# A change to a kernel

A Trainium2 kernel in Tile. Each change is traced through the code before it is run; then its result is given, and at the end why.

## The inputs

From the reference program:

~~~python
D_MODEL = 1024
BATCH = 1
SEQ = 512
DEPTH = 1
MIX_WIDTH = D_MODEL
GDN_HEAD_DIM = 128
GDN_WIDTH = MIX_WIDTH // 2
GDN_HEADS = GDN_WIDTH // GDN_HEAD_DIM
GDN_CONV = 4
GDN_CHUNK = 64
MOBA_HEAD_DIM = 128
MOBA_WIDTH = MIX_WIDTH - GDN_WIDTH
MOBA_HEADS = MOBA_WIDTH // MOBA_HEAD_DIM
MOBA_BLOCK = 256
MOBA_TOPK = 3
MOBA_Q_CHUNK = 16
ROPE_THETA = 500000.0
ROPE_DIMS = MOBA_HEAD_DIM // 4
D_FF = 4 * D_MODEL
PLE_DIM = 256
RMS_EPS = 1e-6
IN_PROJ = 4 * GDN_WIDTH + 2 * GDN_HEADS + 3 * MOBA_WIDTH
IN_SPLITS = (GDN_WIDTH, 2 * GDN_WIDTH, 3 * GDN_WIDTH, 4 * GDN_WIDTH,
             4 * GDN_WIDTH + GDN_HEADS, 4 * GDN_WIDTH + 2 * GDN_HEADS,
             4 * GDN_WIDTH + 2 * GDN_HEADS + MOBA_WIDTH,
             4 * GDN_WIDTH + 2 * GDN_HEADS + 2 * MOBA_WIDTH)
kernel_name = "hybrid_gdn_moba_parallel_block"
_drawn_inputs = setup_inputs
def setup_inputs(seed: int = 0) -> dict:
    key = jax.random.key(seed)
    ks = jax.random.split(key, 18)
    f32 = jnp.float32
    def nrm(k, shape, scale):
        return jax.random.normal(k, shape, f32) * scale
    dt = jnp.exp(jax.random.uniform(ks[5], (DEPTH, GDN_HEADS), f32, math.log(1e-3), math.log(1e-1)))
    return {
        "x": nrm(ks[0], (BATCH, SEQ, D_MODEL), 1.0),
        "p": nrm(ks[1], (DEPTH, BATCH, SEQ, PLE_DIM), 1.0),
        "w_in": nrm(ks[2], (DEPTH, D_MODEL, IN_PROJ), D_MODEL ** -0.5),
        "conv_w": nrm(ks[3], (DEPTH, GDN_CONV, 3 * GDN_WIDTH), GDN_CONV ** -0.5),
        "a_log": jnp.log(jax.random.uniform(ks[4], (DEPTH, GDN_HEADS), f32, 1.0, 16.0)),
        "dt_bias": dt + jnp.log(-jnp.expm1(-dt)),
        "gdn_norm_w": 1.0 + nrm(ks[6], (DEPTH, GDN_HEAD_DIM), 0.02),
        "w_out": nrm(ks[7], (DEPTH, MIX_WIDTH, D_MODEL), MIX_WIDTH ** -0.5),
        "attn_pre_norm": 1.0 + nrm(ks[8], (DEPTH, D_MODEL), 0.02),
        "attn_post_norm": 1.0 + nrm(ks[9], (DEPTH, D_MODEL), 0.02),
        "mlp_pre_norm": 1.0 + nrm(ks[10], (DEPTH, D_MODEL), 0.02),
        "mlp_post_norm": 1.0 + nrm(ks[11], (DEPTH, D_MODEL), 0.02),
        "w_up": nrm(ks[12], (DEPTH, D_MODEL, D_FF), D_MODEL ** -0.5),
        "w_down": nrm(ks[13], (DEPTH, D_FF, D_MODEL), D_FF ** -0.5),
        "w_ple": nrm(ks[14], (DEPTH, PLE_DIM, D_MODEL), PLE_DIM ** -0.5),
        "w_ple_gate": nrm(ks[15], (DEPTH, D_MODEL, D_MODEL), D_MODEL ** -0.5),
    }
def setup_inputs(seed=0):
    import zlib
    import numpy as np
    out = dict(_drawn_inputs(seed))
    spreads = {}
    factors = {'gdn_norm_w': 10.845,
     'attn_post_norm': 10.621,
     'mlp_pre_norm': 14.76,
     'mlp_post_norm': 18.533}
    for name, (base, spread) in spreads.items():
        noise = np.random.default_rng([zlib.crc32(name.encode()), seed]).standard_normal(out[name].shape)
        drawn = base * np.exp(spread * noise) if base else spread * noise
        out[name] = __import__('jax').numpy.asarray(drawn.astype(out[name].dtype))
    for name, factor in factors.items():
        out[name] = (out[name] * factor).astype(out[name].dtype)
    return out
~~~

## The kernel

This version passes the check below.

~~~python
from contextlib import ExitStack
import numpy as np
import concourse.bass as bass
import concourse.tile as tile
from concourse import mybir
from concourse._compat import with_exitstack
F32 = mybir.dt.float32
F32R = mybir.dt.float32r
AF = mybir.ActivationFunctionType
ALU = mybir.AluOpType
AX = mybir.AxisListType.X
P = 128
T = 512
NT = T // P
D = 1024
KT = D // P
H = 4
DH = 128
FF = 4096
PLE = 256
EPS = 1e-6
ATT_SCALE = DH ** -0.5
C_Z = 1536
C_BA = 2048
C_MV = 2056
C_MQ = 2568
C_MK = 3080
BLK = 32
LVL = (32, 64)
K_ID = 0
K_TRI = 128
K_ONE = 256
K_LVL = 384
K_NEG = K_LVL + len(LVL) * 128
K_NGT = K_NEG + 128
K_END = K_NGT + 128
def constants():
    r = np.arange(P)
    c = np.zeros((P, K_END), np.float32)
    c[:, K_ID:K_ID + P] = np.eye(P)
    c[:, K_TRI:K_TRI + P] = r[:, None] <= r[None, :]
    c[:, K_ONE:K_ONE + P] = 1.0
    low = lambda s: (r[:, None] // (2 * s) == r[None, :] // (2 * s)) & (r[:, None] // s % 2 == 1) & (r[None, :] // s % 2 == 0)
    for i, s in enumerate(LVL):
        c[:, K_LVL + i * P:K_LVL + (i + 1) * P] = low(s)
    c[:, K_NEG:K_NEG + P] = np.where(r[None, :] > r[:, None], -3.0e38, 0.0)
    c[:, K_NGT:K_NGT + P] = np.where(r[None, :] < r[:, None], -3.0e38, 0.0)
    return c
def rope():
    inv = np.float32(500000.0) ** (-np.arange(16, dtype=np.float32) * np.float32(2.0 / 32))
    ang = np.arange(T, dtype=np.float32)[None, :] * inv[:, None].astype(np.float32)
    cos, sin = np.cos(ang), np.sin(ang)
    return np.concatenate([np.tile(np.concatenate([cos, cos]), (H, 1)), np.tile(np.concatenate([-sin, sin]), (H, 1))], 1)
@with_exitstack
def hybrid_layer(ctx: ExitStack, tc: tile.TileContext, x, p, w_in, w_out, w_up, w_down, w_ple, w_gate,
                 norms, small, consts, rot, out):
    nc = tc.nc
    PS = bass.MemoryType.PSUM
    cp = ctx.enter_context(tc.tile_pool(name="cp", bufs=1))
    wp = ctx.enter_context(tc.tile_pool(name="wp", bufs=1))
    act = ctx.enter_context(tc.tile_pool(name="act", bufs=1))
    ph2 = ExitStack()
    ps = ctx.enter_context(tc.tile_pool(name="ps", bufs=1, space=PS))
    def pmm(name):
        return ps.tile([P, 512], F32, tag="mm", bufs=2, name=name)
    def ptr(name):
        return ps.tile([P, 512], F32, tag="tr", bufs=2, name=name)
    def plv(name):
        return ps.tile([P, 512], F32, tag="lv", bufs=2, name=name)
    def pmo(name):
        return ps.tile([P, 512], F32, tag="mo", bufs=2, name=name)
    turn_no = [0]
    def pany(name):
        turn_no[0] += 1
        return (pmm, plv, pmo)[turn_no[0] % 3](name)
    def j4(ap):
        return ap.rearrange("p (j c) -> p j c", j=4)
    def bc(ap):
        return ap[:, None, :].to_broadcast([P, 4, ap.shape[-1]])
    def col(ap):
        return ap[:, :, None].to_broadcast([P, ap.shape[1], P])
    ph1 = ExitStack()
    e = ph1.enter_context(tc.tile_pool(name="e", bufs=1))
    kc = cp.tile([P, K_END], F32, name="kc")
    sm = cp.tile([P, 57], F32, name="sm")
    nw0 = e.tile([P, D], F32, name="nw0")
    x_h = [e.tile([P, D], F32, tag="x", bufs=4, name=f"x{t}") for t in range(NT)]
    load_x = lambda t: nc.sync.dma_start(x_h[t], x[t * P:(t + 1) * P, :])
    p_in = e.tile([P, NT, PLE], F32, name="p_in")
    nc.sync.dma_start(kc[:, K_ID:K_ID + P], consts[:, K_ID:K_ID + P])
    nc.sync.dma_start(p_in, p.rearrange("(t q) c -> q t c", q=P))
    warm = cp.tile([P, 1], F32, name="warm")
    nc.vector.memset(warm, 0.0)
    nc.scalar.activation(warm, warm, AF.Square)
    ident = kc[:, K_ID:K_ID + P]
    tri = kc[:, K_TRI:K_TRI + P]
    ones = kc[:, K_ONE:K_ONE + P]
    lvl = [kc[:, K_LVL + i * P:K_LVL + (i + 1) * P] for i in range(len(LVL))]
    neg = kc[:, K_NEG:K_NEG + P]
    ngt = kc[:, K_NGT:K_NGT + P]
    conv_w = sm[:, 0:48].rearrange("p (f i) -> p f i", i=4)
    gnorm = sm[:, 48:49]
    alog = sm[:, 49:53]
    dtb = sm[:, 53:57]
    half = cp.tile([P, 16], F32, name="half")
    nc.gpsimd.memset(half, -0.5)
    root = cp.tile([P, 4], F32, name="root")
    nc.gpsimd.memset(root, 0.5)
    def rsqrt(dst, ss, scale, n, eps=EPS):
        nc.gpsimd.tensor_scalar(dst, ss, scale, eps, op0=ALU.mult, op1=ALU.add)
        nc.gpsimd.tensor_tensor(dst, dst, half[:, :n], op=ALU.pow)
    more, loads = None, []
    def load_w(src, k0, nk, cols, name):
        n = nk * cols
        raw = wp.tile([P, 1040], F32, tag="raw", bufs=3, name=f"{name}_r")
        own = more and len(loads) % 8 > 3
        loads.append(name)
        hi = (more if own else wp).tile([P, 1040], F32R, tag="hi", bufs=4, name=f"{name}_h")
        lo = (more if own else wp).tile([P, 1040], F32R, tag="lo", bufs=4, name=f"{name}_l")
        nc.sync.dma_start(raw[:, :n].rearrange("p (k c) -> p k c", k=nk),
                          src[k0 * P:(k0 + nk) * P, :].rearrange("(k p) c -> p k c", p=P))
        nc.scalar.copy(hi[:, :n], raw[:, :n])
        nc.vector.tensor_sub(lo[:, :n], raw[:, :n], hi[:, :n].bitcast(F32))
        return (hi[:, :n].rearrange("p (k c) -> p k c", k=nk), lo[:, :n].rearrange("p (k c) -> p k c", k=nk))
    def load_chunk(src, cols, name, nk=KT):
        per = min(nk, 1024 // cols if cols <= 512 else 2)
        got = []
        for k0 in range(0, nk, per):
            hi, lo = load_w(src, k0, per, cols, f"{name}_{k0}")
            got += [(hi[:, i, :], lo[:, i, :]) for i in range(per)]
        return got
    def load_rows(src, name, order):
        got = {}
        for k0 in order:
            hi, lo = load_w(src, k0, 2, 512, f"{name}_{k0}")
            for i in range(2):
                got[k0 + i] = (hi[:, i, :], lo[:, i, :])
        return got
    def mm3(dst, l, r, start, stop, w_right=False):
        nc.tensor.matmul(dst, l[0], r[0], start=start, stop=False)
        ops = [(l[0], r[1]), (l[1], r[0])]
        for i, (a, b) in enumerate(ops[::-1] if w_right else ops):
            nc.tensor.matmul(dst, a, b, start=False, stop=stop and i == 1)
    def split_act(name, tag):
        return (act.tile([P, 512], F32R, tag=tag, bufs=16, name=f"{name}h"),
                act.tile([P, 512], F32R, tag=tag, bufs=16, name=f"{name}l"))
    def split_big(name):
        return (act.tile([P, KT, T], F32R, tag="Ah", bufs=1, name=f"{name}h"),
                act.tile([P, KT, T], F32R, tag="Al", bufs=1, name=f"{name}l"))
    def put_split(dst, src):
        nc.scalar.copy(dst[0], src)
        nc.vector.tensor_sub(dst[1], src, dst[0].bitcast(F32))
    def transpose_in(u, dst, t, name):
        for q in range(2):
            pt = ptr(f"{name}{t}_{q}")
            for i in range(4):
                k = 4 * q + i
                nc.tensor.transpose(pt[:, i * P:(i + 1) * P], u[:, k * P:(k + 1) * P], ident)
            s = (slice(None), slice(4 * q, 4 * q + 4), slice(t * P, (t + 1) * P))
            put_split((dst[0][s], dst[1][s]), j4(pt))
    uT = split_big("uT")
    dr = ctx.enter_context(tc.tile_pool(name="dr", bufs=1, space=bass.MemoryType.DRAM))
    hf = lambda i: slice(i * 512, (i + 1) * 512)
    wl = [load_chunk(w_ple[:, hf(i)], 512, f"wl{i}", nk=2) for i in range(2)]
    load_x(0)
    nc.sync.dma_start(nw0, norms[0:1, :].to_broadcast([P, D]))
    wv = []
    for t in range(NT):
        wv += load_chunk(w_in[t * 256:(t + 1) * 256, C_BA:C_BA + 520], 520, f"wv{t}", nk=2)
        if t == 0:
            load_x(1)
        if t == 1:
            load_x(2)
            load_x(3)
    nc.sync.dma_start(sm, small)
    nc.sync.dma_start(kc[:, P:], consts[:, P:])
    tk = lambda t: slice(t * P, (t + 1) * P)
    ple = dr.tile([2, T, 512], F32, name="ple")
    pT = [e.tile([P, 2, T], F32R, name=n) for n in ("pTh", "pTl")]
    for t in range(NT):
        pt = ptr(f"ppt{t}")
        for k in range(2):
            nc.tensor.transpose(pt[:, tk(k)], p_in[:, t, tk(k)], ident)
        put_split((pT[0][:, :, tk(t)], pT[1][:, :, tk(t)]), pt[:, 0:2 * P].rearrange("p (k c) -> p k c", k=2))
    def embed(i):
        for t in range(NT):
            pt = pany(f"pl{i}_{t}")
            for k in range(2):
                mm3(pt, (pT[0][:, k, tk(t)], pT[1][:, k, tk(t)]), wl[i][k], k == 0, k == 1, True)
            s = e.tile([P, 512], F32, tag="pl", bufs=8, name=f"pls{i}_{t}")
            (nc.vector.tensor_copy if t % 2 else nc.scalar.copy)(s, pt)
            nc.sync.dma_start(ple[i, tk(t), :], s)
    for t in range(NT):
        ss = e.tile([P, 1], F32, tag="s1", bufs=4, name=f"ss{t}")
        u = e.tile([P, D], F32, tag="u", bufs=2, name=f"u{t}")
        nc.scalar.activation(u, x_h[t], AF.Square, accum_out=ss)
        r = e.tile([P, 1], F32, tag="r1", bufs=4, name=f"r{t}")
        rsqrt(r, ss, 1.0 / D, 1)
        nc.vector.scalar_tensor_tensor(u, x_h[t], r, nw0, op0=ALU.mult, op1=ALU.mult)
        transpose_in(u, uT, t, "ut")
    for i in range(2):
        embed(i)
    ph1.close()
    g = ph2.enter_context(tc.tile_pool(name="g", bufs=1, reuse_waits="tile"))
    ba = g.tile([P, NT, 8], F32, name="ba")
    mov = g.tile([P, NT, 512], F32, name="mov")
    for t in range(NT):
        pts = []
        for a in (0, 260):
            pt = pany(f"wv{t}_{a}")
            for k in range(KT):
                mm3(pt[:, :260], (uT[0][:, k, tk(t)], uT[1][:, k, tk(t)]), (wv[k][0][:, a:a + 260], wv[k][1][:, a:a + 260]),
                    k == 0, k == KT - 1, True)
            pts.append(pt)
        nc.vector.tensor_copy(ba[:, t, :], pts[0][:, 0:8])
        nc.scalar.copy(mov[:, t, 0:252], pts[0][:, 8:260])
        nc.scalar.copy(mov[:, t, 252:512], pts[1][:, 0:260])
    n16 = lambda name: g.tile([P, H, NT], F32, name=name)
    beta, gg, e1, e2, zz, pp = (n16(n) for n in ("beta", "gg", "e1", "e2", "zz", "pp"))
    ba_t = ba.rearrange("p t c -> p c t")
    nc.scalar.activation(e1, ba_t[:, 0:4, :], AF.Exp, scale=-1.0)
    nc.vector.tensor_scalar_add(e1, e1, 1.0)
    nc.vector.reciprocal(beta, e1)
    dtb4 = dtb[:, :, None].to_broadcast([P, H, NT])
    nc.vector.tensor_add(gg, ba_t[:, 4:8, :], dtb4)
    nc.vector.scalar_tensor_tensor(e1, gg, -1.0, gg, op0=ALU.mult, op1=ALU.max)
    nc.scalar.activation(e1, e1, AF.Exp, scale=-1.0)
    nc.vector.tensor_scalar_add(e2, e1, 2.0)
    nc.vector.reciprocal(e2, e2)
    nc.vector.tensor_mul(e1, e1, e2)
    nc.vector.tensor_mul(zz, e1, e1)
    nc.vector.tensor_scalar(pp, zz, 1.0 / 17, None, op0=ALU.mult)
    for c in (15, 13, 11, 9, 7, 5, 3, 1):
        nc.vector.scalar_tensor_tensor(pp, pp, 1.0 / c, zz if c > 1 else e1, op0=ALU.add, op1=ALU.mult)
    nc.vector.tensor_scalar(gg, gg, 0.0, 0.5, op0=ALU.max, op1=ALU.mult)
    nc.vector.tensor_add(pp, pp, gg)
    ea = g.tile([P, H], F32, name="ea")
    nc.scalar.activation(ea, alog, AF.Exp)
    nc.vector.tensor_scalar_mul(ea, ea, -2.0)
    gpad = g.tile([P, P], F32, name="gpad")
    nc.gpsimd.memset(gpad, 0.0)
    nc.vector.tensor_mul(gpad[:, 0:16].rearrange("p (h t) -> p h t", h=H), pp, ea[:, :, None].to_broadcast([P, H, NT]))
    def proj_conv(c, h, y):
        f = c * 4 + h
        w = load_chunk(w_in[:, f * P:(f + 1) * P], P, f"w{c}{h}")
        pm = pmm(f"pc{c}{h}")
        for k in range(KT):
            mm3(pm, w[k], (uT[0][:, k, :], uT[1][:, k, :]), k == 0, k == KT - 1)
        nc.scalar.activation(y, pm, AF.Copy, scale=conv_w[:, f, 3:4])
        for i in (1, 2, 3):
            nc.vector.scalar_tensor_tensor(y[:, i:], pm[:, :T - i], conv_w[:, f, 3 - i:4 - i], y[:, i:],
                                           op0=ALU.mult, op1=ALU.add)
        th = g.tile([P, T], F32, tag="F", bufs=3, name=f"th{c}{h}")
        nc.scalar.activation(th, y, AF.Tanh, scale=0.5)
        nc.vector.scalar_tensor_tensor(y, th, 1.0, y, op0=ALU.add, op1=ALU.mult)
    def turned(src, name):
        pt = ptr(name)
        for j in range(4):
            nc.tensor.transpose(pt[:, tk(j)], src[:, tk(j)], ident)
        return pt
    def sumsq(src, dst, name):
        for j in range(4):
            jk = g.tile([P, P], F32, tag="junk", bufs=2, name=f"{name}{j}")
            nc.scalar.activation(jk, src[:, tk(j)], AF.Square, accum_out=dst[:, j:j + 1])
    small4 = lambda name: g.tile([P, 4], F32, name=name)
    XX = [g.tile([P, 16, P], F32, tag="X", bufs=2, name=n) for n in ("XT", "X")]
    for x_ in XX:
        nc.gpsimd.memset(x_, 0.0)
    scr = dr.tile([16, 4, BLK, BLK], F32, name="scr")
    scx = dr.tile([2, 16, 4, BLK, BLK], F32, name="scx")
    gc, gl, eg, dk, neg_eg = (g.tile([P, 16], F32, name=n) for n in ("gc", "gl", "eg", "dk", "neg_eg"))
    hs = lambda h: slice(4 * h, 4 * h + 4)
    E = []
    def decays():
        pg = plv("pgc")
        nc.tensor.matmul(pg[:, 0:P], tri, gpad, start=True, stop=True)
        nc.tensor.matmul(pg[:, P:2 * P], ones, gpad, start=True, stop=True)
        nc.vector.tensor_copy(gc, pg[:, 0:16])
        nc.vector.tensor_copy(gl, pg[:, P:P + 16])
        nc.vector.tensor_sub(dk, gl, gc)
        nc.scalar.activation(dk, dk, AF.Exp)
        nc.scalar.activation(eg, gc, AF.Exp)
        nc.scalar.activation(gl, gl, AF.Exp)
        nc.vector.tensor_scalar_mul(neg_eg, eg, -1.0)
        for h in range(H):
            pG = plv(f"pG{h}")
            for j in range(4):
                nc.tensor.transpose(pG[:, tk(j)], gc[:, 4 * h + j:4 * h + j + 1].to_broadcast([P, P]), ident)
            Eh = act.tile([P, 4, P], F32, tag="B", bufs=16, name=f"E{h}")
            for j in range(4):
                nc.vector.scalar_tensor_tensor(Eh[:, j, :], pG[:, tk(j)], gc[:, 4 * h + j:4 * h + j + 1], ngt,
                                               op0=ALU.subtract, op1=ALU.add)
            nc.scalar.activation(Eh, Eh, AF.Exp)
            E.append(Eh)
    kF, kd, NTt, rho, irt = [], [], [], [], []
    def key_head(h):
        kf = kF[h]
        pkk = plv(f"pkk{h}")
        for j in range(4):
            nc.tensor.matmul(pkk[:, tk(j)], kf[:, tk(j)], kf[:, tk(j)], start=True, stop=True)
        pk = turned(kf, f"ptk{h}")
        ss, rh, ir = (small4(f"{n}{h}") for n in ("ssk", "rho", "irt"))
        sumsq(pk, ss, f"jk{h}")
        nc.vector.tensor_scalar_add(ss, ss, 4 * EPS)
        nc.vector.reciprocal(rh, ss)
        nc.vector.tensor_mul(rh, rh, beta[:, h, :])
        nc.gpsimd.tensor_tensor(ir, ss, root, op=ALU.pow)
        nc.gpsimd.tensor_scalar(ir, ir, 0.5, None, op0=ALU.mult)
        rho.append(rh)
        irt.append(ir)
        nt = act.tile([P, 4, P], F32, tag="B", bufs=16, name=f"NT{h}")
        for j in range(4):
            nc.vector.scalar_tensor_tensor(nt[:, j, :], pkk[:, tk(j)], rh[:, j:j + 1], E[h][:, j, :],
                                           op0=ALU.mult, op1=ALU.mult)
        NTt.append(nt)
        for b in range(4):
            s = slice(b * BLK, (b + 1) * BLK)
            nc.sync.dma_start(scr[hs(h), b].rearrange("j r c -> r j c"), nt[s, :, s])
        kdh = g.tile([P, 4, P], F32, tag="kd", bufs=4, name=f"kd{h}")
        nc.vector.tensor_mul(kdh, j4(pk), col(dk[:, hs(h)]))
        kd.append(kdh)
    for h in range(H):
        kF.append(g.tile([P, T], F32, tag="kF", bufs=4, name=f"kF{h}"))
        proj_conv(1, h, kF[h])
        if h == 1:
            decays()
            key_head(0)
        if h:
            key_head(h)
    M = g.tile([64, 2, BLK, BLK], F32, tag="M", bufs=1, name="M")
    N_, V_ = M[:, 0], M[:, 1]
    flat = lambda ap: ap.rearrange("p r c -> p (r c)")
    nc.gpsimd.memset(flat(V_), 0.0)
    nc.gpsimd.memset(flat(V_)[:, ::BLK + 1], 1.0)
    nc.sync.dma_start(flat(N_), scr.rearrange("u b r c -> (u b) (r c)"))
    for k in range(BLK - 1):
        a, b = k + 1, BLK - 1 - k
        tm = g.tile([64, a, b], F32, tag="tm", bufs=2, name=f"tm{k}")
        nc.vector.tensor_mul(tm, V_[:, :a, k:k + 1].to_broadcast([64, a, b]), N_[:, k:k + 1, a:].to_broadcast([64, a, b]))
        nc.vector.tensor_sub(V_[:, :a, a:], V_[:, :a, a:], tm)
    nc.sync.dma_start(scx[0].rearrange("u b r c -> (u b) (r c)"), flat(V_))
    nc.scalar.copy(N_.rearrange("p r c -> p c r"), V_)
    nc.sync.dma_start(scx[1].rearrange("u b r c -> (u b) (r c)"), flat(N_))
    for i in (1, 0):
        for b in range(4):
            s = slice(b * BLK, (b + 1) * BLK)
            nc.sync.dma_start(XX[i][s, :, s], scx[i, :, b].rearrange("u r c -> r u c"))
    u0, mixT = [], {}
    def gdn_head(h):
        qf = g.tile([P, T], F32, tag="qF", bufs=2, name=f"qF{h}")
        proj_conv(0, h, qf)
        pkq = ptr(f"pkq{h}")
        for j in range(4):
            nc.tensor.matmul(pkq[:, tk(j)], kF[h][:, tk(j)], qf[:, tk(j)], start=True, stop=True)
        at = g.tile([P, 4, P], F32, tag="AT", bufs=2, name=f"AT{h}")
        nc.vector.tensor_mul(at, j4(pkq), E[h])
        pq = turned(qf, f"ptq{h}")
        ss, rq = small4(f"ssq{h}"), small4(f"rq{h}")
        sumsq(pq, ss, f"jq{h}")
        rsqrt(rq, ss, 1.0, 4, 4 * EPS)
        nc.gpsimd.tensor_scalar(rq, rq, ATT_SCALE, None, op0=ALU.mult)
        vf = g.tile([P, T], F32, tag="F", bufs=3, name=f"vF{h}")
        proj_conv(2, h, vf)
        pv = turned(vf, f"pv{h}")
        u = g.tile([P, 4, P], F32, tag="u0", bufs=4, name=f"u{h}")
        nc.vector.tensor_mul(u, j4(pv), col(irt[h]))
        u0.append(u)
        def scan():
            S = None
            for j in range(4):
                n = f"{j}{h}"
                rhs = o = u[:, j, :]
                c1 = slice(4 * h + j, 4 * h + j + 1)
                if j:
                    p1 = plv(f"ks{n}")
                    nc.tensor.matmul(p1[:, 0:P], kF[h][:, tk(j)], S, start=True, stop=True)
                    nc.tensor.matmul(p1[:, P:2 * P], qf[:, tk(j)], S, start=True, stop=True)
                    nc.vector.scalar_tensor_tensor(rhs, p1[:, 0:P], neg_eg[:, c1], rhs, op0=ALU.mult, op1=ALU.add)
                p2 = plv(f"vn{n}")
                nc.tensor.matmul(p2[:, 0:P], XT[:, 4 * h + j, :], rhs, start=True, stop=True)
                vn = g.tile([P, P], F32, tag="vn", bufs=4, name=f"vn{n}_s")
                nc.scalar.activation(vn, p2[:, 0:P], AF.Copy, scale=rho[h][:, j:j + 1])
                if j:
                    nc.scalar.activation(o, p1[:, P:2 * P], AF.Copy, scale=eg[:, c1])
                p3 = plv(f"po{n}")
                if j < 3:
                    nc.tensor.matmul(p3[:, P:2 * P], kd[h][:, j, :], vn, start=True, stop=True)
                nc.tensor.matmul(p3[:, 0:P], at[:, j, :], vn, start=True, stop=True)
                if j < 3:
                    S2 = g.tile([P, P], F32, tag="S", bufs=4, name=f"S{n}")
                    if j:
                        nc.vector.scalar_tensor_tensor(S2, S, gl[:, c1], p3[:, P:2 * P], op0=ALU.mult, op1=ALU.add)
                    else:
                        nc.vector.tensor_copy(S2, p3[:, P:2 * P])
                    S = S2
                if j:
                    nc.vector.tensor_add(o, p3[:, 0:P], o)
                else:
                    nc.scalar.copy(o, p3[:, 0:P])
        def finish():
            s = small4(f"so{h}")
            sumsq(u.rearrange("p j c -> p (j c)"), s, f"jo{h}")
            nc.vector.tensor_mul(s, s, rq)
            nc.vector.tensor_mul(s, s, rq)
            rsqrt(s, s, 1.0 / DH, 4)
            nc.vector.scalar_tensor_tensor(s, s, 0.5, rq, op0=ALU.mult, op1=ALU.mult)
            for j in range(4):
                nc.scalar.activation(u[:, j, :], u[:, j, :], AF.Copy, scale=s[:, j:j + 1])
        return scan, finish
    rope_t = g.tile([P, 2, T], F32, name="rope")
    nc.sync.dma_start(rope_t, rot.rearrange("q (i t) -> q i t", i=2))
    def proj_rot(c0, name):
        dst = [act.tile([P, T], F32, tag="B", bufs=16, name=f"{name}{h}") for h in range(H)]
        a, b = (g.tile([P, T], F32, tag=n, bufs=1, name=f"{name}{n}") for n in ("ra", "rb"))
        for h in range(H):
            r = slice(32 * h, 32 * h + 32)
            w = load_chunk(w_in[:, c0 + h * P:c0 + (h + 1) * P], P, f"w{name}{h}")
            pm = pmm(f"p{name}{h}")
            for k in range(KT):
                mm3(pm, w[k], (uT[0][:, k, :], uT[1][:, k, :]), k == 0, k == KT - 1)
            nc.scalar.copy(dst[h], pm)
            nc.scalar.copy(a[r], pm[r])
            for i in range(2):
                nc.sync.dma_start(b[32 * h + 16 * i:32 * h + 16 * i + 16], a[32 * h + 16 - 16 * i:32 * h + 32 - 16 * i])
        nc.vector.tensor_mul(a, a, rope_t[:, 0])
        nc.vector.tensor_mul(b, b, rope_t[:, 1])
        nc.vector.tensor_add(b, a, b)
        for h in range(H):
            r = slice(32 * h, 32 * h + 32)
            nc.sync.dma_start(dst[h][r], b[r])
        return dst
    mok, moq = proj_rot(C_MK, "mk"), proj_rot(C_MQ, "mq")
    heads = [gdn_head(0)]
    XT, X = XX
    left = lambda ap, n: ap.rearrange("p (a c) -> p a c", c=2 * n)[:, :, 0:n]
    h64 = lambda pt: pt[:, 0:256].rearrange("p (j c) -> p j c", c=64)
    for i, n in enumerate(LVL):
        for h in range(H):
            py = plv(f"py{i}{h}")
            for j in range(4):
                nc.tensor.matmul(h64(py)[:, j, :], NTt[h][:, j, :], left(X[:, 4 * h + j, :], n), start=True, stop=True)
            Y = g.tile([P, 4, 64], F32, tag="Y", bufs=2, name=f"Y{i}{h}")
            mask = left(lvl[i], n)[:, None, :, :].to_broadcast([P, 4, 64 // n, n])
            cut = lambda ap: ap.rearrange("p j (a c) -> p j a c", c=n)
            nc.vector.tensor_mul(cut(Y), cut(h64(py)), mask)
            pw = plv(f"pw{i}{h}")
            if n < 64:
                for j in range(4):
                    nc.tensor.matmul(h64(pw)[:, j, :], XT[:, 4 * h + j, :], Y[:, j, :], start=True, stop=True)
                xl = X[:, hs(h), :].rearrange("p j (a c) -> p j a c", c=2 * n)[:, :, :, 0:n]
                nc.vector.tensor_sub(xl, xl, cut(h64(pw)))
                px = plv(f"px{i}{h}")
                for j in range(4):
                    nc.tensor.transpose(px[:, tk(j)], X[:, 4 * h + j, :], ident)
                nc.scalar.copy(XT[:, hs(h), :], j4(px))
            else:
                pw_ = h64(pw)[0:64]
                for j in range(4):
                    nc.tensor.matmul(pw_[:, j, :], Y[:, j, :], XT[:, 4 * h + j, 64:], start=True, stop=True)
                nc.vector.tensor_sub(XT[0:64, hs(h), 64:], XT[0:64, hs(h), 64:], pw_)
    def moba_head(h):
        PT = g.tile([P, 4, T], F32, tag="M", bufs=1, name=f"PT{h}")
        for i in range(4):
            N = (i + 1) * P
            sc = pmo(f"sc{h}_{i}")
            nc.tensor.matmul(sc[:, :N], moq[h][:, tk(i)], mok[h][:, :N], start=True, stop=True)
            nc.vector.tensor_add(sc[:, tk(i)], sc[:, tk(i)], neg)
            mx = g.tile([P, 1], F32, tag="mx", bufs=3, name=f"mx{h}_{i}")
            nc.vector.reduce_max(mx, sc[:, :N], axis=AX)
            nc.vector.tensor_scalar_mul(mx, mx, -ATT_SCALE)
            pr = g.tile([P, T], F32, tag="pr", bufs=2, name=f"pr{h}_{i}")
            sum_ = g.tile([P, 1], F32, tag="sum", bufs=3, name=f"sum{h}_{i}")
            nc.scalar.activation(pr[:, :N], sc[:, :N], AF.Exp, bias=mx, scale=ATT_SCALE, accum_out=sum_)
            nc.vector.reciprocal(sum_, sum_)
            nc.vector.tensor_scalar(pr[:, :N], pr[:, :N], sum_, None, op0=ALU.mult)
            pt = pmo(f"prt{h}_{i}")
            for j in range(i + 1):
                nc.tensor.transpose(pt[:, tk(j)], pr[:, tk(j)], ident)
            nc.scalar.copy(PT[:, 0:i + 1, tk(i)], pt[:, :N].rearrange("p (j c) -> p j c", c=P))
        po = pmo(f"pav{h}")
        for j in range(4):
            nc.tensor.matmul(po[:, j * P:], mov[:, j, tk(h)], PT[:, j, j * P:], start=j == 0, stop=j == 3)
        mixT[4 + h] = split_act(f"mx{h}", "B")
        put_split(mixT[4 + h], po)
    ends = []
    for h in range(H):
        scan, finish = heads[0] if h == 0 else gdn_head(h)
        scan()
        ends.append(finish)
        moba_head(h)
        if h:
            ends.pop(0)()
    ends.pop(0)()
    for h in range(H):
        w = load_chunk(w_in[:, C_Z + h * P:C_Z + (h + 1) * P], P, f"wz{h}")
        pz = pmm(f"pz{h}")
        for k in range(KT):
            mm3(pz, w[k], (uT[0][:, k, :], uT[1][:, k, :]), k == 0, k == KT - 1)
        z = g.tile([P, T], F32, tag="qF", bufs=2, name=f"z{h}")
        nc.scalar.activation(z, pz, AF.Tanh, scale=0.5)
        nc.vector.scalar_tensor_tensor(z, z, 1.0, pz, op0=ALU.add, op1=ALU.mult)
        pt = turned(u0[h].rearrange("p j c -> p (j c)"), f"pot{h}")
        nc.vector.scalar_tensor_tensor(z, pt, gnorm, z, op0=ALU.mult, op1=ALU.mult)
        m = split_act(f"mg{h}", "B")
        nc.scalar.copy(m[0], z)
        nc.vector.tensor_sub(m[1], z, m[0].bitcast(F32))
        mixT[h] = m
    ph2.close()
    m_ = ctx.enter_context(tc.tile_pool(name="m", bufs=1, reuse_waits="tile"))
    more = ctx.enter_context(tc.tile_pool(name="wp2", bufs=1, reuse_waits="tile"))
    loads.clear()
    nw = []
    for i in (1, 2):
        w_t = m_.tile([P, D], F32, tag="nw", bufs=2, name=f"nw{i}")
        nc.sync.dma_start(w_t, norms[i:i + 1, :].to_broadcast([P, D]))
        nw.append(w_t)
    h_t = [m_.tile([P, D], F32, name=f"h{t}") for t in range(NT)]
    def sum_half(src, dst, name):
        jk = m_.tile([P, 512], F32, tag="njk", bufs=2, name=f"{name}j")
        nc.scalar.activation(jk, src, AF.Square, accum_out=dst)
    def ss_tile(name):
        return m_.tile([P, 2], F32, tag="ns", bufs=10, name=f"{name}s")
    def norm_r(ss, name):
        r = m_.tile([P, 1], F32, tag="nr", bufs=3, name=f"{name}r")
        nc.gpsimd.tensor_add(r, ss[:, 0:1], ss[:, 1:2])
        rsqrt(r, r, 1.0 / D, 1)
        return r
    u2T = split_big("u2T")
    wo = load_rows(w_out[:, hf(0)], "wo0", (4, 6, 0, 2))
    ks = (4, 5, 6, 7, 0, 1, 2, 3)
    def out_proj(pt, t, k):
        mm3(pt, (mixT[k][0][:, tk(t)], mixT[k][1][:, tk(t)]), wo[k], k == ks[0], k == ks[-1])
    po_ss = [ss_tile(f"pn{t}") for t in range(NT)]
    pts = [pany(f"po0{t}") for t in range(NT)]
    for k in ks:
        for t in range(NT):
            out_proj(pts[t], t, k)
    for t in range(NT):
        pt = pts[t]
        nc.vector.tensor_copy(h_t[t][:, hf(0)], pt)
        sum_half(pt, po_ss[t][:, 0:1], f"pn0{t}")
    wo = load_rows(w_out[:, hf(1)], "wo1", (4, 6, 0, 2))
    xrs, r2s = [], []
    EARLY = 4
    w_b = {}
    def load_up(b):
        w_b[b] = load_chunk(w_up[:, tk(b)], P, f"wu{b}")
    for b in range(EARLY):
        load_up(b)
    for t in range(NT):
        xr = m_.tile([P, D], F32, tag="acc", bufs=4, name=f"xr{t}")
        nc.sync.dma_start(xr, x[tk(t), :])
        pt = pany(f"po1{t}")
        for k in ks:
            out_proj(pt, t, k)
            if t > 1 and k == ks[1]:
                transpose_in(xrs[t - 2], u2T, t - 2, "u2")
        sum_half(pt, po_ss[t][:, 1:2], f"pn1{t}")
        r = norm_r(po_ss[t], f"pn{t}")
        ss = ss_tile(f"mn{t}")
        for i, src in enumerate((h_t[t][:, hf(0)], pt)):
            hh = h_t[t][:, hf(i)]
            nc.vector.scalar_tensor_tensor(hh, src, r, nw[0][:, hf(i)], op0=ALU.mult, op1=ALU.mult)
            nc.vector.tensor_add(hh, hh, xr[:, hf(i)])
        for i in range(2):
            hh = h_t[t][:, hf(i)]
            nc.vector.tensor_mul(xr[:, hf(i)], hh, nw[1][:, hf(i)])
            sum_half(hh, ss[:, i:i + 1], f"mn{i}{t}")
        xrs.append(xr)
        r2 = m_.tile([P, 1], F32, tag="r2", bufs=4, name=f"r2_{t}")
        nc.gpsimd.tensor_add(r2, ss[:, 0:1], ss[:, 1:2])
        nc.gpsimd.tensor_scalar(r2, r2, 1.0 / D, EPS, op0=ALU.mult, op1=ALU.add)
        nc.vector.reciprocal(r2, r2)
        r2s.append(r2)
    NG = 4
    f_b = {}
    def up(b, c0, c1):
        if b not in w_b:
            load_up(b)
        if b not in f_b:
            f_b[b] = split_act(f"f{b}", "B")
        w, ft = w_b[b], f_b[b]
        pt = pany(f"pu{b}_{c0}")
        n = c1 - c0
        for k in range(KT):
            mm3(pt[:, :n], w[k], (u2T[0][:, k, c0:c1], u2T[1][:, k, c0:c1]), k == 0, k == KT - 1)
        a = m_.tile([P, 512], F32, tag="ra", bufs=3, name=f"a{b}_{c0}")
        nc.scalar.activation(a[:, :n], pt[:, :n], AF.Relu)
        nc.scalar.activation(ft[0][:, c0:c1], a[:, :n], AF.Square)
        nc.vector.tensor_mul(a[:, :n], a[:, :n], a[:, :n])
        nc.vector.tensor_sub(ft[1][:, c0:c1], a[:, :n], ft[0][:, c0:c1].bitcast(F32))
    for b in range(EARLY):
        up(b, 0, T // 2)
        if b in (0, 2):
            transpose_in(xrs[2 + b // 2], u2T, 2 + b // 2, "u2")
    for b in range(EARLY):
        up(b, T // 2, T)
    acc = [m_.tile([P, D], F32, tag="acc", bufs=4, name=f"acc{t}") for t in range(NT)]
    def finish(t):
        r = norm_r(po_ss[t], f"qn{t}")
        for i in range(2):
            a, hh = acc[t][:, hf(i)], h_t[t][:, hf(i)]
            nc.vector.scalar_tensor_tensor(a, a, r, nw[2][:, hf(i)], op0=ALU.mult, op1=ALU.mult)
            nc.vector.tensor_add(hh, hh, a)
    for gi in range(NG):
        for b in range(8 * gi, 8 * gi + 8):
            if b >= EARLY:
                up(b, 0, T)
        f = [f_b[8 * gi + k] for k in range(8)]
        if gi == NG - 1:
            h2T = split_big("h2T")
            nw.append(m_.tile([P, D], F32, tag="nw", bufs=2, name="nw3"))
            nc.sync.dma_start(nw[2], norms[3:4, :].to_broadcast([P, D]))
        for i in range(2):
            w = load_chunk(w_down[gi * D:(gi + 1) * D, hf(i)], 512, f"wd{gi}_{i}")
            pts = [pany(f"pd{gi}_{i}_{t}") for t in range(NT)]
            def down(t, k):
                mm3(pts[t], (f[k][0][:, tk(t)], f[k][1][:, tk(t)]), w[k], k == 0, k == 7)
            def evac(t):
                if gi == 0:
                    nc.scalar.mul(acc[t][:, hf(i)], pts[t], r2s[t])
                else:
                    a = acc[t][:, hf(i)]
                    nc.vector.scalar_tensor_tensor(a, pts[t], r2s[t], a, op0=ALU.mult, op1=ALU.add)
            if gi < NG - 1:
                for k in range(8):
                    for t in range(NT):
                        down(t, k)
                for t in range(NT):
                    evac(t)
                continue
            for t in range(NT):
                for k in range(8):
                    down(t, k)
                evac(t)
                if i == 0:
                    po_ss[t] = ss_tile(f"qn{t}")
                sum_half(acc[t][:, hf(i)], po_ss[t][:, i:i + 1], f"qn{i}{t}")
                if i == 1:
                    finish(t)
                    if t:
                        transpose_in(h_t[t - 1], h2T, t - 1, "h2")
    for i in range(2):
        wg = load_chunk(w_gate[:, hf(i)], 512, f"wg{i}")
        for t in range(NT):
            for c0, c1 in ((0, 512),) if (i, t) != (1, NT - 1) else ((0, 256), (256, 512)):
                n = c1 - c0
                cs = slice(i * 512 + c0, i * 512 + c1)
                pl = m_.tile([P, 512], F32, tag="pl", bufs=3, name=f"ple{i}_{t}_{c0}")
                nc.sync.dma_start(pl[:, :n], ple[i, tk(t), c0:c1])
                pt = pany(f"pg{i}_{t}_{c0}")
                for k in range(KT):
                    mm3(pt[:, :n], (h2T[0][:, k, tk(t)], h2T[1][:, k, tk(t)]), (wg[k][0][:, c0:c1], wg[k][1][:, c0:c1]),
                        k == 0, k == KT - 1)
                s = m_.tile([P, 512], F32, tag="ra", bufs=3, name=f"sg{i}_{t}_{c0}")
                nc.scalar.activation(s[:, :n], pt[:, :n], AF.Tanh, scale=0.5)
                nc.vector.scalar_tensor_tensor(s[:, :n], s[:, :n], 1.0, pl[:, :n], op0=ALU.add, op1=ALU.mult)
                nc.vector.scalar_tensor_tensor(s[:, :n], s[:, :n], 0.5, h_t[t][:, cs], op0=ALU.mult, op1=ALU.add)
                nc.sync.dma_start(out[tk(t), cs], s[:, :n])
            if (i, t) == (0, 1):
                transpose_in(h_t[-1], h2T, NT - 1, "h2")
_INS = ["x", "p", "w_in", "w_out", "w_up", "w_down", "w_ple", "w_ple_gate"]
def kernel(**inputs):
    import concourse.bacc as bacc
    from concourse.bass_utils import run_bass_kernel_spmd
    nc = bacc.Bacc("TRN2", target_bir_lowering=False, num_devices=1)
    a = {k: np.asarray(v) for k, v in inputs.items()}
    arrays = {}
    for name in _INS:
        v = a[name]
        arrays[name] = np.ascontiguousarray(v.reshape(v.shape[-2:]))
    col = np.arange(128).reshape(4, 32)
    swap = lambda h: [h if i == 0 else 0 if i == h else i for i in range(4)]
    head = np.concatenate([128 * h + col[swap(h)].ravel() for h in range(H)])
    order = np.concatenate([np.arange(C_MV), 3080 + np.arange(512), 2056 + head, 2568 + head])
    arrays["w_in"] = np.ascontiguousarray(arrays["w_in"][:, order])
    arrays["norms"] = np.concatenate([a[k] for k in ("attn_pre_norm", "attn_post_norm", "mlp_pre_norm", "mlp_post_norm")], 0)
    conv = a["conv_w"][0].reshape(4, 12, P).transpose(2, 1, 0).reshape(P, 48)
    wide = lambda v: np.broadcast_to(v.reshape(1, -1), (P, v.size))
    arrays["small"] = np.ascontiguousarray(np.concatenate(
        [conv, a["gdn_norm_w"].reshape(P, 1), wide(a["a_log"]), wide(a["dt_bias"])], 1))
    arrays["consts"] = constants()
    arrays["rope"] = rope()
    args = [nc.dram_tensor(f"in_{n}", v.shape, mybir.dt.from_np(v.dtype), kind="ExternalInput").ap() for n, v in arrays.items()]
    args.append(nc.dram_tensor("out", (T, D), F32, kind="ExternalOutput").ap())
    with tile.TileContext(nc) as tc:
        hybrid_layer(tc, *args)
    r = run_bass_kernel_spmd(nc, [{f"in_{n}": v for n, v in arrays.items()}], core_ids=[0])
    return r.results[0]["out"].reshape(1, T, D)
~~~

## The check

Each version is built for the chip and then run in the instruction-level simulator with its race detector on. The run must end, and the outputs must be finite and agree with the reference within bounds. A version can fail by a data race, a semaphore race, a deadlock, NaN or inf, wrong values, a read of memory that it has not written, or a refusal by the build. The simulator fills memory that was never written with NaN and refuses most reads of bytes that still belong to an earlier tile. Tile gives a tile its slot at its first write; tiles of one tag take their slots in the order in which the code first writes them, while other ready work may be reordered; a deadlock over slots is found when the kernel is built.

## Change 1, to the kernel above

~~~diff
--- before.py
+++ after.py
@@ -345,73 +345,11 @@
         for b in range(4):
             s = slice(b * BLK, (b + 1) * BLK)
             nc.sync.dma_start(XX[i][s, :, s], scx[i, :, b].rearrange("u r c -> r u c"))
-    u0, mixT = [], {}
-    def gdn_head(h):
-        qf = g.tile([P, T], F32, tag="qF", bufs=2, name=f"qF{h}")
-        proj_conv(0, h, qf)
-        pkq = ptr(f"pkq{h}")
-        for j in range(4):
-            nc.tensor.matmul(pkq[:, tk(j)], kF[h][:, tk(j)], qf[:, tk(j)], start=True, stop=True)
-        at = g.tile([P, 4, P], F32, tag="AT", bufs=2, name=f"AT{h}")
-        nc.vector.tensor_mul(at, j4(pkq), E[h])
-        pq = turned(qf, f"ptq{h}")
-        ss, rq = small4(f"ssq{h}"), small4(f"rq{h}")
-        sumsq(pq, ss, f"jq{h}")
-        rsqrt(rq, ss, 1.0, 4, 4 * EPS)
-        nc.gpsimd.tensor_scalar(rq, rq, ATT_SCALE, None, op0=ALU.mult)
-        vf = g.tile([P, T], F32, tag="F", bufs=3, name=f"vF{h}")
-        proj_conv(2, h, vf)
-        pv = turned(vf, f"pv{h}")
-        u = g.tile([P, 4, P], F32, tag="u0", bufs=4, name=f"u{h}")
-        nc.vector.tensor_mul(u, j4(pv), col(irt[h]))
-        u0.append(u)
-        def scan():
-            S = None
-            for j in range(4):
-                n = f"{j}{h}"
-                rhs = o = u[:, j, :]
-                c1 = slice(4 * h + j, 4 * h + j + 1)
-                if j:
-                    p1 = plv(f"ks{n}")
-                    nc.tensor.matmul(p1[:, 0:P], kF[h][:, tk(j)], S, start=True, stop=True)
-                    nc.tensor.matmul(p1[:, P:2 * P], qf[:, tk(j)], S, start=True, stop=True)
-                    nc.vector.scalar_tensor_tensor(rhs, p1[:, 0:P], neg_eg[:, c1], rhs, op0=ALU.mult, op1=ALU.add)
-                p2 = plv(f"vn{n}")
-                nc.tensor.matmul(p2[:, 0:P], XT[:, 4 * h + j, :], rhs, start=True, stop=True)
-                vn = g.tile([P, P], F32, tag="vn", bufs=4, name=f"vn{n}_s")
-                nc.scalar.activation(vn, p2[:, 0:P], AF.Copy, scale=rho[h][:, j:j + 1])
-                if j:
-                    nc.scalar.activation(o, p1[:, P:2 * P], AF.Copy, scale=eg[:, c1])
-                p3 = plv(f"po{n}")
-                if j < 3:
-                    nc.tensor.matmul(p3[:, P:2 * P], kd[h][:, j, :], vn, start=True, stop=True)
-                nc.tensor.matmul(p3[:, 0:P], at[:, j, :], vn, start=True, stop=True)
-                if j < 3:
-                    S2 = g.tile([P, P], F32, tag="S", bufs=4, name=f"S{n}")
-                    if j:
-                        nc.vector.scalar_tensor_tensor(S2, S, gl[:, c1], p3[:, P:2 * P], op0=ALU.mult, op1=ALU.add)
-                    else:
-                        nc.vector.tensor_copy(S2, p3[:, P:2 * P])
-                    S = S2
-                if j:
-                    nc.vector.tensor_add(o, p3[:, 0:P], o)
-                else:
-                    nc.scalar.copy(o, p3[:, 0:P])
-        def finish():
-            s = small4(f"so{h}")
-            sumsq(u.rearrange("p j c -> p (j c)"), s, f"jo{h}")
-            nc.vector.tensor_mul(s, s, rq)
-            nc.vector.tensor_mul(s, s, rq)
-            rsqrt(s, s, 1.0 / DH, 4)
-            nc.vector.scalar_tensor_tensor(s, s, 0.5, rq, op0=ALU.mult, op1=ALU.mult)
-            for j in range(4):
-                nc.scalar.activation(u[:, j, :], u[:, j, :], AF.Copy, scale=s[:, j:j + 1])
-        return scan, finish
     rope_t = g.tile([P, 2, T], F32, name="rope")
     nc.sync.dma_start(rope_t, rot.rearrange("q (i t) -> q i t", i=2))
     def proj_rot(c0, name):
         dst = [act.tile([P, T], F32, tag="B", bufs=16, name=f"{name}{h}") for h in range(H)]
-        a, b = (g.tile([P, T], F32, tag=n, bufs=1, name=f"{name}{n}") for n in ("ra", "rb"))
+        a, b = (g.tile([P, T], F32, tag="AT", bufs=3, name=f"{name}{n}") for n in ("ra", "rb"))
         for h in range(H):
             r = slice(32 * h, 32 * h + 32)
             w = load_chunk(w_in[:, c0 + h * P:c0 + (h + 1) * P], P, f"w{name}{h}")
@@ -430,7 +368,6 @@
             nc.sync.dma_start(dst[h][r], b[r])
         return dst
     mok, moq = proj_rot(C_MK, "mk"), proj_rot(C_MQ, "mq")
-    heads = [gdn_head(0)]
     XT, X = XX
     left = lambda ap, n: ap.rearrange("p (a c) -> p a c", c=2 * n)[:, :, 0:n]
     h64 = lambda pt: pt[:, 0:256].rearrange("p (j c) -> p j c", c=64)
@@ -458,6 +395,73 @@
                 for j in range(4):
                     nc.tensor.matmul(pw_[:, j, :], Y[:, j, :], XT[:, 4 * h + j, 64:], start=True, stop=True)
                 nc.vector.tensor_sub(XT[0:64, hs(h), 64:], XT[0:64, hs(h), 64:], pw_)
+    u0, qF, AT, rqs, mixT = [], [], [], [], {}
+    def gdn_head(h):
+        qf = g.tile([P, T], F32, tag="qF", bufs=3, name=f"qF{h}")
+        proj_conv(0, h, qf)
+        pkq = ptr(f"pkq{h}")
+        for j in range(4):
+            nc.tensor.matmul(pkq[:, tk(j)], kF[h][:, tk(j)], qf[:, tk(j)], start=True, stop=True)
+        at = g.tile([P, 4, P], F32, tag="AT", bufs=3, name=f"AT{h}")
+        nc.vector.tensor_mul(at, j4(pkq), E[h])
+        pq = turned(qf, f"ptq{h}")
+        ss, rq = small4(f"ssq{h}"), small4(f"rq{h}")
+        sumsq(pq, ss, f"jq{h}")
+        rsqrt(rq, ss, 1.0, 4, 4 * EPS)
+        nc.gpsimd.tensor_scalar(rq, rq, ATT_SCALE, None, op0=ALU.mult)
+        vf = g.tile([P, T], F32, tag="F", bufs=3, name=f"vF{h}")
+        proj_conv(2, h, vf)
+        pv = turned(vf, f"pv{h}")
+        u = g.tile([P, 4, P], F32, tag="u0", bufs=4, name=f"u{h}")
+        nc.vector.tensor_mul(u, j4(pv), col(irt[h]))
+        u0.append(u)
+        qF.append(qf)
+        AT.append(at)
+        rqs.append(rq)
+    def scan(heads):
+        S = {}
+        for j in range(4):
+            p1, p2, p3, vn = {}, {}, {}, {}
+            at4 = lambda h: slice(4 * h + j, 4 * h + j + 1)
+            o = {h: u0[h][:, j, :] for h in heads}
+            if j:
+                for h in heads:
+                    p1[h] = plv(f"ks{j}{h}")
+                    nc.tensor.matmul(p1[h][:, 0:P], kF[h][:, tk(j)], S[h], start=True, stop=True)
+                    nc.tensor.matmul(p1[h][:, P:2 * P], qF[h][:, tk(j)], S[h], start=True, stop=True)
+                    nc.vector.scalar_tensor_tensor(o[h], p1[h][:, 0:P], neg_eg[:, at4(h)], o[h], op0=ALU.mult, op1=ALU.add)
+            for h in heads:
+                p2[h] = ptr(f"vn{j}{h}")
+                nc.tensor.matmul(p2[h][:, 0:P], XT[:, 4 * h + j, :], o[h], start=True, stop=True)
+                vn[h] = g.tile([P, P], F32, tag="vn", bufs=4, name=f"vn{j}{h}_s")
+                nc.scalar.activation(vn[h], p2[h][:, 0:P], AF.Copy, scale=rho[h][:, j:j + 1])
+                if j:
+                    nc.scalar.activation(o[h], p1[h][:, P:2 * P], AF.Copy, scale=eg[:, at4(h)])
+            for h in heads:
+                p3[h] = plv(f"po{j}{h}")
+                if j < 3:
+                    nc.tensor.matmul(p3[h][:, P:2 * P], kd[h][:, j, :], vn[h], start=True, stop=True)
+                nc.tensor.matmul(p3[h][:, 0:P], AT[h][:, j, :], vn[h], start=True, stop=True)
+                if j < 3:
+                    S2 = g.tile([P, P], F32, tag="S", bufs=4, name=f"S{j}{h}")
+                    if j:
+                        nc.vector.scalar_tensor_tensor(S2, S[h], gl[:, at4(h)], p3[h][:, P:2 * P], op0=ALU.mult, op1=ALU.add)
+                    else:
+                        nc.vector.tensor_copy(S2, p3[h][:, P:2 * P])
+                    S[h] = S2
+                if j:
+                    nc.vector.tensor_add(o[h], p3[h][:, 0:P], o[h])
+                else:
+                    nc.scalar.copy(o[h], p3[h][:, 0:P])
+    def finish(h):
+        s, u, rq = small4(f"so{h}"), u0[h], rqs[h]
+        sumsq(u.rearrange("p j c -> p (j c)"), s, f"jo{h}")
+        nc.vector.tensor_mul(s, s, rq)
+        nc.vector.tensor_mul(s, s, rq)
+        rsqrt(s, s, 1.0 / DH, 4)
+        nc.vector.scalar_tensor_tensor(s, s, 0.5, rq, op0=ALU.mult, op1=ALU.mult)
+        for j in range(4):
+            nc.scalar.activation(u[:, j, :], u[:, j, :], AF.Copy, scale=s[:, j:j + 1])
     def moba_head(h):
         PT = g.tile([P, 4, T], F32, tag="M", bufs=1, name=f"PT{h}")
         for i in range(4):
@@ -482,21 +486,20 @@
             nc.tensor.matmul(po[:, j * P:], mov[:, j, tk(h)], PT[:, j, j * P:], start=j == 0, stop=j == 3)
         mixT[4 + h] = split_act(f"mx{h}", "B")
         put_split(mixT[4 + h], po)
-    ends = []
-    for h in range(H):
-        scan, finish = heads[0] if h == 0 else gdn_head(h)
-        scan()
-        ends.append(finish)
+    for h in (0, 2):
+        gdn_head(h)
+        gdn_head(h + 1)
+        scan((h, h + 1))
         moba_head(h)
-        if h:
-            ends.pop(0)()
-    ends.pop(0)()
+        moba_head(h + 1)
+        finish(h)
+        finish(h + 1)
     for h in range(H):
         w = load_chunk(w_in[:, C_Z + h * P:C_Z + (h + 1) * P], P, f"wz{h}")
         pz = pmm(f"pz{h}")
         for k in range(KT):
             mm3(pz, w[k], (uT[0][:, k, :], uT[1][:, k, :]), k == 0, k == KT - 1)
-        z = g.tile([P, T], F32, tag="qF", bufs=2, name=f"z{h}")
+        z = g.tile([P, T], F32, tag="qF", bufs=3, name=f"z{h}")
         nc.scalar.activation(z, pz, AF.Tanh, scale=0.5)
         nc.vector.scalar_tensor_tensor(z, z, 1.0, pz, op0=ALU.add, op1=ALU.mult)
         pt = turned(u0[h].rearrange("p j c -> p (j c)"), f"pot{h}")
~~~

### Trace

1. The hunks in order.
 - Hunk 1 removes `gdn_head` with its closures `scan` and `finish`, and moves `ra`/`rb` in `proj_rot` from own tags (bufs=1 each) to `tag="AT", bufs=3`.
 - Hunk 2 removes `heads = [gdn_head(0)]` before the level merge.
 - Hunk 3 adds after the merge: `gdn_head` (qF bufs 3, AT bufs 3), a `scan(heads)` for two heads with p1/p3 in PSUM tag `lv` and p2 in `tr`, and `finish(h)` with lists `u0, qF, AT, rqs`.
 - Hunk 4 runs heads in pairs (0,1), (2,3), then both `moba_head`s, then both `finish`es; `z` takes qF bufs=3.

2. Space in pool `g`. Before: qF 2, AT 2, ra 1, rb 1, each 512*4 = 2048 bytes, so 6*2048 = 12288. After: qF 3, AT 3, also 12288. `S` and `vn` stay at 4, and the `small4` tiles keep their names and number. There is no growth. Every use of a tag states the same bufs: qF 3 at `qF{h}` and `z{h}`, AT 3 at `AT{h}` and `ra`/`rb`. The [P, T] and [P, 4, P] shapes are both 2 KiB per partition.

3. The AT tag. First writes run mk-ra, mk-rb, mq-ra, mq-rb, AT0, AT1, AT2, AT3. Taken as a ring of three: mk-ra s0, mk-rb s1, mq-ra s2, mq-rb s0 after mk-ra's last read (`nc.vector.tensor_add(b, a, b)` of mk), AT0 s1 after mk-rb's DMAs `nc.sync.dma_start(dst[h][r], b[r])`, AT1 s2, AT2 s0 after mq-rb's DMAs, AT3 s1 after AT0.
 Can mq-rb wait on something that waits on mq-rb? mk-ra's last reader belongs to the mk projection, which needs only the weights, uT and `rope_t`. No. AT3 waits for the readers of AT0 in `scan((0, 1))`, which nothing in `gdn_head(3)` feeds. No cycle.

4. Does `b` in the reused slot get read where unwritten? DMAs write `b[32h+16i : +16]` for h 0..3, i 0..1, that is all 128 partitions, and `a[r]` is written for all four h. Both are full before the multiply.

5. The qF tag: qF0 s0, qF1 s1, qF2 s2, qF3 s0. qF0's last read is `nc.tensor.matmul(p1[h][:, P:2 * P], qF[h][:, tk(j)], S[h]...)` at j=3 in the first scan, traced before `gdn_head(2)`. z0 takes s1 after qF1, and z1..z3 follow qF2, qF3, z0. No later tile is needed by an earlier release.

6. PSUM `lv`, two banks. At j=0: po00, po01. At j=1: ks10, ks11, po10, po11.
 ks10 needs po00 released; its readers are `tensor_copy(S2, ...)` and `nc.scalar.copy(o[h], p3...)`, both traced earlier. po10 needs ks10 released; its last reader is `nc.scalar.activation(o[h], p1[h][:, P:2 * P], ...)`, which waits only for the vn10 matmul to have read `o[h]`.
 Had p2 stayed in `lv`, two live p1 banks would have blocked p2 while p1 waited for p2: a cycle. The new line is `p2[h] = ptr(f"vn{j}{h}")`, so p2 takes `tr` banks. vn10 and vn11 need vn00 and vn01 released, each by its own `vn` activation. j=2 repeats this; j=3 has no S2 and p3 is read by `tensor_add` alone. No cycle.

7. Tag `tr` over the pair: pkq0, ptq0, pv0, pkq1, ptq1, pv1, then vn00 and so on. pkq1 is released by the AT1 multiply, whose slot waits for mq-ra (step 3). ptq is released by `sumsq`, pv by the u multiply. `u0` has four slots for four tiles. All close. The four PSUM tags keep 2 banks each, 8 in total.

8. `has_written` in p1 and p3: two matmuls with start=True and stop=True in one bank on columns 0:128 and 128:256. The Trainium skill's PSUM page says a first matmul clears bits and not data over the bank, and that only an unfinished group suffers. Neither half accumulates, so the data in both stands. Vector and scalar readers of one p3 bank are kept apart by the bank-level dependencies that Tile adds within a tensor.

9. SBUF tags in the scan. `S`: S00, S01, S10, S11, then S20 onto S00. S00's readers are the ks10 matmuls and the S10 update `scalar_tensor_tensor(S2, S[h], ...)`, both before S20; S21 likewise follows S01's readers. In the second pair the ring continues from released tiles. `vn`: vn20 reuses vn00, read only by the po00 matmuls. Both close.

10. The in-place uses of `o[h] = u0[h][:, j, :]`. For j=1, h=0: the vector adds the negative decay term into o, the vn matmul reads o, the scalar overwrites o with p1's second half times eg, and the vector adds p3. The order is the former one per head; the other head touches another u tile. At j=0: matmul reads o, then the copy from p3. Values agree with the former recurrence.

11. Python names. `at4` closes over `j` but is called inside the same trip. `scan((0, 1))` runs after two appends to `u0, qF, AT, rqs`, so indices 0 and 1 exist; `scan((2, 3))` after four. `XT` is bound before. A later `def finish(t)` rebinds the name, but only after the calls `finish(h)` are done. `mixT` is bound before `moba_head` runs. `heads` is now only a parameter.

12. Tag `B`, 16 slots: E 4, NT 4, mk 4, mq 4 fill it. moba_head(0) and (1) need four: at that point E0, E1 have been read by `nc.vector.tensor_mul(at, j4(pkq), E[h])`, NT0..3 by the level merge, and mok/moq 0 and 1 by their scores.
 Were the slots strictly a ring, mx1h and mx1l would wait for E2 and E3, read in `gdn_head(2)` and `(3)`. Does either need moba_head(1)? They use `mm`, `tr`, qF, AT, F, junk, u0, their `small4` tiles and the weights; qF3 and AT3 wait only for the first scan. No cycle in either reading.

13. Weight tags `raw`, `hi`, `lo`: the order is mk, mq, q0, v0, q1, v1, q2... as before, since the merge loads no weights. Tag F: th, vF and th inside each head, three slots, vF freed by `turned`. Tag M: `PT{h}` in order 0..3, each freed by the `po` matmuls.

14. `finish(h)` runs after both scans of its pair, reading the final u and `rqs[h]`, and writes u before `turned(u0[h]...)` in the z loop. Heads 0 to 3 each get it once.

15. Weighing. No fault came out. The riskiest new access is po10 taking ks10's `lv` bank while both heads' p1 are live, closed by p2 being in `tr` through `ptr(f"vn{j}{h}")`. Next is AT0 reusing the rope slot, closed by the tile release after the `dst[h][r]` DMAs. The build should find slots, and the arithmetic is unchanged, so the forecast is a pass.

Verdict before the run: it passes the check (chance of passing: 93 in 100).

### Result

The version passed the check.

## Why change 1 passed

A near version deadlocked:

~~~text
DeadlockException: Deadlock detected!
Tile vn10_1733 (needed by I-1734, InstMatmult from kernel.py::435) is waiting for a slot of tag 'lv' of pool 'ps' (bufs=2); all of that tag's slots are held by ks10_1725, ks11_1729.
Tile qF3_2099 (needed by I-2131, InstActivation from kernel.py::249) is waiting for a slot of tag 'qF' of pool 'g' (bufs=3); all of that tag's slots are held by qF0_1485, qF1_1595, qF2_1989.
Tile wo0_4_h_2687 (needed by I-2690, InstTensorCopy from kernel.py::122) is waiting for a slot of tag 'hi' of pool 'wp' (bufs=4); all of that tag's slots are held by wz0_0_h_2494, wz1_0_h_2538, wz2_0_h_2582, wz3_0_h_2626.
[cut]
~~~

From that version to this one:

~~~diff
--- before.py
+++ after.py
@@ -432,5 +432,5 @@
                     nc.vector.scalar_tensor_tensor(o[h], p1[h][:, 0:P], neg_eg[:, at4(h)], o[h], op0=ALU.mult, op1=ALU.add)
             for h in heads:
-                p2[h] = plv(f"vn{j}{h}")
+                p2[h] = ptr(f"vn{j}{h}")
                 nc.tensor.matmul(p2[h][:, 0:P], XT[:, 4 * h + j, :], o[h], start=True, stop=True)
                 vn[h] = g.tile([P, P], F32, tag="vn", bufs=4, name=f"vn{j}{h}_s")
~~~

The riskiest place is the scan of two heads at once. For j ≥ 1 the loop `p1[h] = plv(f"ks{j}{h}")` runs for both heads, so `ks10` and `ks11` fill both banks of tag `lv` (bufs=2). Each stays held until its last reader, `nc.scalar.activation(o[h], p1[h][:, P:2 * P], ...)`. That write overwrites `o[h]`, so it must follow the `vn` matmul that reads `o[h]`.

The near version put that matmul's output in `lv` too. Its message says so: `vn10` waits for a slot of `lv`, all held by `ks10` and `ks11`. The only differing line is now `p2[h] = ptr(f"vn{j}{h}")`. The output goes to tag `tr`, whose earlier tiles are freed by their own readers, so the matmul runs, the activations free the `ks` banks, and `po10` and `po11` follow. The lines for `qF3` and `wo0_4_h` in the message are likely consequences: `qF0` is read by the first pair's scan, which cannot finish.

The rule comes from the message and the stated slot rule: a tile needs a free slot at its first write. The old one-head scan also drew `p2` from `lv`, but only one `p1` was live, so a second bank remained. The pairing in `scan((h, h + 1))` took that margin away.

The trace in hindsight. Step 6 decided it: it counted two live `p1` banks in `lv`, derived the cycle that would follow with `p2` there, and closed it with the `ptr` line. The near version's message names the same tiles, `ks10` and `ks11`. Recounted: `qF` plus `AT` plus `ra`/`rb` is 6 * 2048 = 12288 bytes before and after; tag `B` is filled by 4+4+4+4 = 16 tiles; four PSUM tags of 2 make 8 banks. The result settles the doubts of steps 3, 5 and 12 about reused slots as far as the build and the simulator go; a run on a chip is not run.

To carry over. When a per-head loop is changed to keep two heads in flight, count the tiles of each PSUM tag that stay live until a later tile's first write has run; if they fill the tag's bufs, that later tile finds no free slot there, and another tag whose earlier tiles are freed by their own readers cures it, or more bufs where the 8 banks are not all taken.
